# A change to a kernel

A Trainium2 kernel in raw Bass. Each change is traced through the code before it is run; then its result is given, and at the end why.

## The inputs

From the reference program:

~~~python
D_MODEL = 1024
BATCH = 1
SEQ = 512
DEPTH = 1
DEC_BATCH = 8
DEC_SEQ = 1
PAST_LEN = 4096
PAGE_SIZE = 128
N_META = 16
RWKV_WIDTH = D_MODEL // 2
RWKV_HEAD_DIM = 64
RWKV_HEADS = RWKV_WIDTH // RWKV_HEAD_DIM
DECAY_LORA = 64
AAA_LORA = 64
GATE_LORA = 128
SHIFT_WIDTH = 3 * RWKV_WIDTH + DECAY_LORA + AAA_LORA + GATE_LORA
LNX_EPS = 64e-5
RET_WIDTH = D_MODEL // 2
RET_HEADS = 4
RET_KEY_DIM = RET_WIDTH // RET_HEADS
RET_VAL_DIM = RET_WIDTH // RET_HEADS
RET_CHUNK = 128
ROPE_BASE = 10000.0
IN_WIDTH = SHIFT_WIDTH + 4 * RET_WIDTH + 2 * D_MODEL
N_GROUPS = 4
EXPERTS_PER_GROUP = 4
N_EXPERTS = N_GROUPS * EXPERTS_PER_GROUP
TOP_K = 2
EXPERT_FF = 256
RMS_EPS = 1e-6
kernel_name = "rwkv7_retention_hier_moe_step"
F32 = jnp.float32
_drawn_inputs = setup_inputs
def setup_inputs(seed: int = 0) -> dict:
    key = jax.random.key(seed)
    ks = jax.random.split(key, 40)
    n = lambda i, shape, s: jax.random.normal(ks[i], shape, F32) * s
    L = DEPTH
    return {
        'x_prompt': n(0, (BATCH, SEQ, D_MODEL), 1.0),
        'x_sample': n(1, (DEC_BATCH, DEC_SEQ, D_MODEL), 1.0),
        'state_wkv': n(2, (L, DEC_BATCH, RWKV_HEADS, RWKV_HEAD_DIM, RWKV_HEAD_DIM), 1.0),
        'state_shift': n(3, (L, DEC_BATCH, SHIFT_WIDTH), 1.0),
        'state_ret': n(4, (L, DEC_BATCH, RET_HEADS, RET_KEY_DIM, RET_VAL_DIM), 0.5),
        'meta_tokens': n(5, (N_META, D_MODEL), 1.0),
        'norm1_g': 1.0 + n(6, (L, D_MODEL), 0.05),
        'w_in': n(7, (L, D_MODEL, IN_WIDTH), D_MODEL ** -0.5),
        'shift_mu': jax.random.uniform(ks[8], (L, SHIFT_WIDTH), F32),
        'decay_w0': jax.random.uniform(ks[9], (L, RWKV_WIDTH), F32, -6.0, 1.0),
        'decay_up': n(10, (L, DECAY_LORA, RWKV_WIDTH), 0.1),
        'aaa_a0': n(11, (L, RWKV_WIDTH), 0.1),
        'aaa_up': n(12, (L, AAA_LORA, RWKV_WIDTH), 0.5 * AAA_LORA ** -0.5),
        'gate_up': n(13, (L, GATE_LORA, RWKV_WIDTH), GATE_LORA ** -0.5),
        'k_k': 0.85 + n(14, (L, RWKV_WIDTH), 0.05),
        'k_a': 1.0 + n(15, (L, RWKV_WIDTH), 0.05),
        'r_k': n(16, (L, RWKV_HEADS, RWKV_HEAD_DIM), 0.1),
        'lnx_w': 1.0 + n(17, (L, RWKV_WIDTH), 0.05),
        'lnx_b': n(18, (L, RWKV_WIDTH), 0.01),
        'w_branch_a': n(19, (L, RWKV_WIDTH, D_MODEL), RWKV_WIDTH ** -0.5),
        'w_branch_b': n(20, (L, RET_WIDTH, D_MODEL), RET_WIDTH ** -0.5),
        'w_out': n(21, (L, D_MODEL, D_MODEL), D_MODEL ** -0.5),
        'norm2_g': 1.0 + n(22, (L, D_MODEL), 0.05),
        'router_group_w': n(23, (L, D_MODEL, N_GROUPS), D_MODEL ** -0.5),
        'router_group_b': n(24, (L, N_GROUPS), 0.01),
        'router_expert_w': n(25, (L, D_MODEL, N_EXPERTS), D_MODEL ** -0.5),
        'router_expert_b': n(26, (L, N_EXPERTS), 0.01),
        'expert_w_gate': n(27, (L, N_EXPERTS, D_MODEL, EXPERT_FF), D_MODEL ** -0.5),
        'expert_w_up': n(28, (L, N_EXPERTS, D_MODEL, EXPERT_FF), D_MODEL ** -0.5),
        'expert_w_down': n(29, (L, N_EXPERTS, EXPERT_FF, D_MODEL), EXPERT_FF ** -0.5),
        'final_norm_g': 1.0 + n(30, (D_MODEL,), 0.05),
    }
def setup_inputs(seed=0):
    import zlib
    import numpy as np
    out = dict(_drawn_inputs(seed))
    spreads = {}
    factors = {'lnx_b': 5.41, 'router_group_b': 7.312, 'router_expert_b': 8.0}
    for name, (base, spread) in spreads.items():
        noise = np.random.default_rng([zlib.crc32(name.encode()), seed]).standard_normal(out[name].shape)
        drawn = base * np.exp(spread * noise) if base else spread * noise
        out[name] = jnp.asarray(drawn.astype(out[name].dtype))
    for name, factor in factors.items():
        out[name] = (out[name] * factor).astype(out[name].dtype)
    return out
~~~

## The kernel

This version passes the check below. Parts that the changes do not touch are left out, as marked.

~~~python
import math
from contextlib import ExitStack
import numpy as np
import concourse.bass as bass
from concourse import mybir
F32 = mybir.dt.float32
I32 = mybir.dt.int32
BF16 = mybir.dt.bfloat16
ALU = mybir.AluOpType
ACT = mybir.ActivationFunctionType
AX = mybir.AxisListType
P = 128
D = 1024
KD = D // P
META, SEQ, NB = 16, 512, 8
TP = META + SEQ
T = TP + NB
# ... lines 18 to 30 left out
TT = (T + P - 1) // P
# ... lines 32 to 34 left out
NPASS = NE * CAP // P
NWE = 6
UNUSED = 4096
LATE = 3
# ... lines 39 to 121 left out
def order():
# ... lines 123 to 220 left out
    def norms(g):
# ... lines 222 to 304 left out
def hybrid_step(nc, I, O):
    with ExitStack() as ctx:
        E = ctx.enter_context
        sem_names = set()
        def sem(name):
            assert name not in sem_names
            sem_names.add(name)
            return E(nc.semaphore(name))
        NARENA = 51840
        arena = E(nc.sbuf_tensor("arena", [P, NARENA], F32))
        top = [0]
        def at(n, *dims, start=None):
            if start is None:
                start = top[0]
                top[0] += n
            assert start + n <= NARENA, (start, n)
            a = arena[:, start:start + n]
            if len(dims) == 2:
                return a.rearrange("p (a b) -> p a b", a=dims[0])
            if len(dims) == 3:
                return a.rearrange("p (a b c) -> p a b c", a=dims[0], b=dims[1])
            if len(dims) == 4:
                return a.rearrange("p (a b c d) -> p a b c d", a=dims[0], b=dims[1], c=dims[2])
            return a
# ... lines 329 to 340 left out
        base = top[0]
# ... lines 342 to 354 left out
        top[0] = base
# ... lines 356 to 371 left out
        top[0] = raw0
# ... lines 373 to 393 left out
        top[0] = max(top[0], raw0 + 4096 + 6144)
# ... lines 395 to 399 left out
        lnx_eps = at(1)
        dummy = at(1)
# ... lines 402 to 414 left out
        ident, bones, ones, perm = cc("ident"), cc("bones"), cc("ones"), cc("perm")
        psum = E(nc.psum_tensor("psum", [P, 4096], F32))
        def bank(b, n=512, rows=P):
            return psum[0:rows, 512 * b:512 * b + n]
# ... lines 419 to 487 left out
        def job_ps(step, n=HT, rows=P):
            return bank(SLOT[step][0], n, rows)
# ... lines 490 to 507 left out
        def bc(a, n):
            return a.unsqueeze(len(a.shape)).broadcast_to(list(a.shape) + [n])
        def pairs(a):
            return a.unsqueeze(1).broadcast_to([a.shape[0], NP] + list(a.shape[1:]))
        a0, a1, u_gone = base + KD * KD * P, base + KD * KD * P + 6144, vec_end + 6144
        we = [at(6144, start=x) for x in (a0, a1, base, mg0, vec_end, raw0 + 4096)]
        assert a0 + 6144 * 2 <= raw0 + 4096 and raw0 + 4096 + 6144 <= mg0
        w_gu = [x[:, 0:4096].rearrange("p (k f) -> p k f", k=KD) for x in we]
        w_dn = [x[:, 4096:6144].rearrange("p (f d) -> p f d", f=2) for x in we]
        x2t = at(TT * D, TT, D, start=raw0 + 4096)
        xf = at(TT * D, TT, D, start=vec_end)
        late = at(LATE * D, LATE, D, start=raw0 + 4096)
        top[0] = a1 + 6144
# ... lines 521 to 523 left out
        assert top[0] <= raw0 + 4096
        yo = at(2 * D, 2, D, start=base + 6144)
        assert base + 6144 + 2 * D <= a0
        fin = [yo[:, 0, :], yo[:, 1, :], at(D, start=vec_end + TT * D)]
        assert (TT + 1) * D <= 6144
        junk = at(D, start=mg0 + 6144)
        assert mg0 + 6144 + D <= mg0 + 2 * KD * T
        top[0] = mg0 + 6144 + D
# ... lines 532 to 548 left out
        assert top[0] <= mg0 + 2 * KD * T
        top[0] = u_gone
        g_row = at(D)
        ug0 = top[0]
# ... lines 553 to 558 stand in the diff
        quad = at(20)
        bias = at(20)
        lg = at(TT * 20, TT, 20)
        ll = at(NS * 4, NS, 4)
        gt = at(NS * 16, NS, 4, 4)
        eq = at(NS * 16, NS, 4, 4)
        mx = at(NS)
        ssq = at(TT)
# ... lines 567 to 573 stand in the diff
        onehot = E(nc.sbuf_tensor("onehot", [P, 2, TT, P], BF16))
        to_pass = E(nc.sbuf_tensor("to_pass", [P, 2 * TT, 2, NPASS], BF16))
        w_pass = E(nc.sbuf_tensor("w_pass", [P, 2 * TT, 3, NPASS], BF16))
# ... lines 577 to 580 left out
        eps2 = E(nc.sbuf_tensor("eps2", [P, 1], F32))
        fs = E(nc.sbuf_tensor("fs", [P, TT + LATE + 1], F32))
        rs = E(nc.sbuf_tensor("rs", [P, TT + LATE], F32))
        u2_dram = nc.dram_tensor("u2_rows", [T, D], F32, kind="Internal").ap()
        x2_dram = nc.dram_tensor("x2_rows", [T, D], F32, kind="Internal").ap()
# ... lines 586 to 589 left out
        d_ld = sem("d_ld")
# ... lines 591 to 607 left out
        def rows_of(t):
            return LASTT if t == TT - 1 else P
        def u2_rows(t):
            return (yo if t // 2 == 1 else u2b)[0:rows_of(t), t % 2, :]
        def load_gu(eng, i):
            eng.dma_start(we[i % NWE][:, 0:4096], I["w_gu"][expert_at(i)]).then_inc(s_we[i % NWE], 16)
        def load_dn(eng, i):
            eng.dma_start(we[i % NWE][:, 4096:6144], I["w_dn"][expert_at(i)]).then_inc(s_wd[i % NWE], 16)
# ... lines 616 to 618 left out
        def route(dve, v, run, tt):
            dve.wait_ge(d_rt, 2)
            run(v.reciprocal(rstd[:, 2:TT], rstd[:, 2:TT]), d_rc)
            dve.wait_ge(d_lg, 1)
            for t in range(TT):
                n = rows_of(t)
                run(v.scalar_tensor_tensor(lg[0:n, t, :], bank(6, 512, n)[:, 20 * t:20 * t + 20], rstd[0:n, t:t + 1],
                                           bias[0:n], ALU.mult, ALU.add))
            run(v.tensor_copy(ll[:, 0:TT, :], lg[:, :, 0:4]))
            run(v.tensor_copy(ll[:, TT:NS, :].rearrange("p (t g) e -> p t (g e)", t=TT), lg[:, :, 4:20]))
            run(v.tensor_reduce(mx, ll, AX.X, ALU.max))
            me = bc(ll, 4)
# ... lines 631 to 633 left out
            tt(ll, ll, bc(mx, 4), ALU.subtract, s=d_ll)
            tt(eq, eq, cc("tie", 4, 4).unsqueeze(1).broadcast_to([P, NS, 4, 4]))
            tt(gt, gt, eq, ALU.add)
            run(v.tensor_reduce(rank, gt, AX.X, ALU.add))
            run(v.tensor_scalar(ga, rank[:, 0:TT, :], 0.5, None, ALU.is_lt))
            tt(ga, ga, bc(cc("valid"), 4))
            gax = bc(ga.rearrange("p t g -> p (t g)"), 4)
            for i in range(2):
                fv = ff[:, i].rearrange("p t (g e) -> p (t g) e", g=NG)
                run(v.scalar_tensor_tensor(fv, rank[:, TT:NS, :], float(i), gax, ALU.is_equal, ALU.mult))
            tt(selb[:, :, :], ff[:, 0], ff[:, 1], ALU.add, s=d_sel)
            tt(tq, ff, cc("code").unsqueeze(1).unsqueeze(1).broadcast_to([P, 2, TT, NE]))
            run(v.tensor_reduce(first, tq, AX.X, ALU.add))
# ... lines 647 to 649 left out
            run(v.tensor_reduce(place, tq, AX.X, ALU.add))
            run(v.tensor_reduce(cnt[:, 0:1], bank(7)[:, NE * TT:NE * TT + NE], AX.X, ALU.max))
            tt(cnt[:, 1:ROUNDS], cnt[:, 0:1].broadcast_to([P, ROUNDS - 1]), cc("more"), ALU.is_gt)
            run(v.tensor_reduce(cnt[:, 6:7], cnt[:, 1:ROUNDS], AX.X, ALU.add))
            run(v.tensor_scalar(n_rounds[:, :], cnt[:, 6:7], 1.0, None, ALU.add), d_n)
# ... lines 655 to 657 left out
        def _(sp):
            def half_of_x(hf):
                for k in range(0, KD, 2):
                    sp.dma_start(u[:, k:k + 2, cols(hf)], I["x"][:, k:k + 2, cols(hf)]).then_inc(s_x[hf][k // 2], 16)
            half_of_x(0)
            half_of_x(1)
            sp.dma_start(con[:, 0:NFIRST], I["con"][:, 0:NFIRST]).then_inc(s_load, 16)
            sp.dma_start(vec, I["vec"]).then_inc(s_load, 16)
            def tables():
                for dst, src in ((con[:, NFIRST + P:NKEEP], I["con"][:, NFIRST + P:NKEEP]), (con1, I["con"][:, NKEEP:NCON]), (shs, I["sh0"]), (up_wa, I["up_wa"]),
                                 (up_g, I["up_g"])):
                    sp.dma_start(dst, src).then_inc(s_load2, 16)
            def weights(i):
# ... lines 671 to 675 left out
                sp.dma_start(wt[:, i % NW, 0:nk, :], I["w_" + KINDS[kind]][m]).then_inc(s_w[i % NW], 16)
            for i in range(len(WTILES)):
                if i == 2:
                    tables()
                if i == NW:
                    sp.dma_start(s_new, I["rets0"]).then_inc(s_rets, 16)
                if i == 14 + NW:
                    sp.wait_ge(s_sn, RH)
                    sp.wait_ge(s_roq, RH)
                    sp.dma_start(O["rets"], s_new).then_inc(s_out, 16)
                if i == 15 + NW:
                    for h in range(RH):
                        job_read(sp, ("j_rst", h))
                    sp.dma_start(O["retp"], ret_st).then_inc(s_out, 16)
                if i == 16 + 8:
                    sp.wait_ge(s_ph, 1)
                    sp.dma_start(ws, I["wkv0"]).then_inc(s_sld, 16)
                weights(i)
                if i == WIDX[("j_bb", 7, 0)] + NW:
                    job_done(sp, ("j_bb", 7, 1))
                    sp.dma_start(w_ba[0], I["w_ba"][0:4].rearrange("m p k c -> p m k c")).then_inc(s_ba[0], 16)
            sp.wait_ge(s_st, NCH + 1)
            sp.wait_ge(s_ps, 2 * NCH)
            sp.dma_start(w_ba[1], I["w_ba"][4:8].rearrange("m p k c -> p m k c")).then_inc(s_ba[1], 16)
            sp.dma_start(O["wkvp"], st[:, NCH % 2]).then_inc(s_out, 16)
            sp.wait_ge(s_raw, SHIFT_TILES)
            sp.dma_start(O["shift"], sh).then_inc(s_out, 16)
            sp.wait_ge(s_ws, NP)
            sp.dma_start(O["wkvs"], ws).then_inc(s_out, 16)
            sp.wait_ge(s_ys, NP)
            for i in range(2):
                m = slice(4 * i, 4 * i + 4)
                sp.dma_start(w_out[:, m], I["w_out"][m].rearrange("m p k c -> p m k c")).then_inc(s_wo[i], 16)
                if i == 0:
                    for q in range(2):
                        job_done(sp, ("j_proj", GA0 + 7, q))
                    sp.dma_start(u, I["x"]).then_inc(s_xr, 16)
                    for dst, src in ((wr[:, :, 0:20], I["w_r"]), (bias, I["b_r"])):
                        sp.dma_start(dst, src).then_inc(d_ld, 16)
            sp.wait_ge(s_out, 16 * 5)
# ... lines 716 to 721 stand in the diff
                sp.wait_ge(d_xc, t + 1)
                sp.dma_start(x2_dram[t * P:t * P + rows_of(t), :], x2t[0:rows_of(t), t, :]).then_inc(d_x2w, 16)
            def u2_out(t):
                sp.wait_ge(d_u2, t + 1)
                sp.dma_start(u2_dram[t * P:t * P + rows_of(t), :], u2_rows(t)).then_inc(d_u2w[t % 2], 16)
# ... lines 727 to 735 left out
        def _(pe):
# ... lines 737 to 759 left out
            for step in STEPS:
# ... lines 761 to 781 left out
                elif kind in ("j_vt", "j_kt", "j_t4"):
# ... lines 783 to 787 left out
                    else:
                        pe.wait_ge(s_kq, ROPES.index(("j_rope", RH + h, 1)) + 1)
# ... lines 790 to 809 left out
                elif kind == "rs_b":
                    h = step[1]
                    pe.wait_ge(s_sn, h + 1)
                    pe.wait_ge(s_kq, ROPES.index(("j_rope", h, 1)) + 1)
# ... lines 814 to 823 left out
                elif kind == "j_score":
# ... lines 825 to 827 left out
                    pe.wait_ge(s_kq, ROPES.index(("j_rope", RH + h, 1)) + 1)
# ... lines 829 to 857 left out
                elif kind == "j_lora":
# ... lines 859 to 861 left out
                    rows = {"w": slice(0, 64), "a": slice(64, P), "g": slice(0, P)}[k]
# ... lines 863 to 1114 left out
        def _(act):
            own = [0]
            def run(ins, s=None):
                if s is None:
                    own[0] += 1
                    ins.then_inc(s_act, 1)
                    act.wait_ge(s_act, own[0])
                else:
                    ins.then_inc(s, 1)
# ... lines 1124 to 1127 left out
            for step in STEPS:
# ... lines 1129 to 1184 left out
                elif kind == "j_orms":
                    _, h, hf = step
                    job_done(act, step)
                    f(tmp[:, h, cols(hf)], job_ps(step), ACT.Sqrt, scale=1.0 / P, bias=eps, s=free)
                elif kind == "lora_in":
# ... lines 1190 to 1192 left out
                    f(gd, gd, ACT.Sigmoid, s=s_lin)
                elif kind == "j_lora":
# ... lines 1195 to 1198 left out
                    else:
                        f((ly if k == "w" else b_f)[:, p, cols(hf)], job_ps(step), ACT.Sigmoid,
                          bias=vv("w0" if k == "w" else "a0", p), s=free)
                elif kind == "j_kkn":
                    job_done(act, step)
                    f(tmp[:, step[1], cols(step[2])], job_ps(step), ACT.Sqrt, s=free)
                elif kind == "wk_e":
# ... lines 1206 to 1214 left out
                    f(ep[:, c % 2, :, 1:w + 1], ly[:, :, t0:t0 + w], ACT.Exp, scale=-DECAY, s=s_e)
                    f(en[:, :, 0:w], ly[:, :, t0:t0 + w], ACT.Exp, scale=DECAY, s=s_e)
                    if c == 0:
                        f(wsmp, ly[:, :, TP:T], ACT.Exp, scale=-DECAY, s=s_sw)
# ... lines 1219 to 1245 left out
                elif kind == "j_mean":
                    job_read(act, step)
                    f(un(tmp, step[1]), un(ly, step[1]), ACT.Square, s=s_vsd)
                elif kind == "j_var":
                    job_done(act, step)
                    n0, _, c0, c1 = VAR[step[1]]
                    if step[1] == 2:
                        f(un(tmp, n0), job_ps(step, NP * (c1 - c0)).rearrange("t (p k) -> t p k", p=NP), ACT.Sqrt,
                          scale=1.0 / 64, bias=lnx_eps, s=free)
                    else:
                        f(tmp[:, 0, c0:c1], job_ps(step, c1 - c0), ACT.Sqrt, scale=1.0 / 64, bias=lnx_eps, s=free)
                elif kind == "x2":
                    act.wait_ge(s_out, 16 * 5)
                    act.wait_ge(d_x, 1)
                    for t in range(2):
                        f(x2t[:, t, :], psum[:, 1024 * (t + 1):1024 * (t + 2)], s=d_xc)
                    act.wait_ge(d_lt, 1)
                    act.wait_ge(d_ld, 48)
                    f(logt[:, cols(0)], bank(6, HT), s=d_ltc)
                    act.wait_ge(d_xc, 2)
                    for t in range(2):
                        f(junk, x2t[:, t, :], ACT.Square, accum_out=ssq[:, t:t + 1], s=d_ss)
                        act.wait_ge(d_ss, t + 1)
                    f(rstd[:, 0:2], ssq[:, 0:2], ACT.Sqrt, scale=1.0 / D, bias=eps2[:, :], s=d_rt)
                    act.wait_ge(d_rc, 1)
                    for t in range(2):
                        f(u2_rows(t), x2t[:, t, :], ACT.Copy, scale=rstd[:, t:t + 1], s=d_u2)
                elif kind == "route":
# ... lines 1274 to 1276 left out
                    for t in range(2, TT):
                        act.wait_ge(d_x, 2 if t < TT - 1 else 3)
                        n = rows_of(t)
                        f(junk[0:n], src[t - 2], ACT.Square, accum_out=ssq[0:n, t:t + 1], s=d_ss)
                        act.wait_ge(d_ss, t + 1)
                    f(rstd[:, 2:TT], ssq[:, 2:TT], ACT.Sqrt, scale=1.0 / D, bias=eps2[:, :], s=d_rt)
                    act.wait_ge(d_rc, 2)
                    act.wait_ge(d_u2w[0], 16)
                    for t in range(2, TT):
                        n = rows_of(t)
                        f(u2_rows(t), src[t - 2], ACT.Copy, scale=rstd[0:n, t:t + 1], s=d_u2)
                    for t in range(2, TT):
                        n = rows_of(t)
# ... lines 1290 to 1293 left out
        def _(dve):
# ... lines 1295 to 1297 left out
            def run(ins, s=None):
                s = s_dve if s is None else s
                counts[s.name] = counts.get(s.name, 0) + 1
                ins.then_inc(s, 1)
                if s.name in alone:
                    dve.wait_ge(s, counts[s.name])
# ... lines 1304 to 1306 left out
            def tt(out, a, b, op=ALU.mult, s=None):
# ... lines 1308 to 1315 left out
            run(v.memset(lnx_eps, LNX_EPS))
            nsig = 0
            for step in STEPS:
# ... lines 1319 to 1325 left out
                elif kind == "j_norm":
# ... lines 1327 to 1330 left out
                    run(v.reciprocal(tmp[:, 1, cols(hf)], tmp[:, 0, cols(hf)]))
                    for k in range(KD):
                        x = u[:, k, cols(hf)]
                        stt(x, x, vv("norm1_g", k), tmp[:, 1, cols(hf)], ALU.mult, ALU.mult, s=s_u)
# ... lines 1335 to 1530 left out
                elif kind in ("sm_a", "j_sk", "sm_b", "j_sv", "sm_c", "sm_y", "j_sy", "sm_d"):
# ... lines 1532 to 1554 left out
                    elif kind == "sm_d":
                        job_read(dve, ("j_sy", p))
                        run(v.tensor_reduce(ly[:, p, TP:T], a2, AX.X, ALU.add), s_ys)
                    else:
                        ps = job_ps(step, 512).rearrange("k (b v) -> k b v", b=NB)
# ... lines 1560 to 1566 left out
                elif kind == "j_mean":
                    n = step[1]
                    job_done(dve, step)
                    stt(un(ly, n), un_ps(kind, n), -1.0 / 64, un(ly, n), ALU.mult, ALU.add, s=free)
                elif kind == "ln_r":
# ... lines 1572 to 1575 left out
                    if g == 2:
                        run(v.reciprocal(un(tmp, n0), un(tmp, n0)))
                    else:
                        x = tmp[:, 0, c0 + i * (c1 - c0) // 2:c0 + (i + 1) * (c1 - c0) // 2]
                        run(v.reciprocal(x, x), s_rc if i else None)
                elif kind == "j_bc":
# ... lines 1582 to 1584 left out
                    for p in range(p0, p1):
                        y = ly[:, p, c0:c1]
                        run(v.scalar_tensor_tensor(y, y, vv("lnw", p), un_ps(kind, n)[:, p - p0, :], ALU.mult, ALU.mult),
                            free if p == p1 - 1 else None)
                elif kind in ("ln_w", "ln_b"):
# ... lines 1590 to 1593 left out
                    for q in [p] if n < 6 else range(p, p1):
                        x, y = tmp[:, q, c0:c1], ly[:, q, c0:c1]
                        if kind == "ln_w":
                            stt(y, y, vv("lnw", q), x, ALU.mult, ALU.mult)
# ... lines 1598 to 1617 left out
                elif kind == "rt_in":
                    run(v.memset(eps2[:, :], EPS))
                    run(v.tensor_scalar(lost[:, :], cc("valid"), -4096.0, 4096.0, ALU.mult, ALU.add))
                    run(v.memset(ssq, 1.0))
                    run(v.memset(lg, 0.0))
                    run(v.memset(cnt, 0.0))
                    run(v.tensor_copy(trib[:, :], cc("tri")))
                    run(v.tensor_copy(oneb[:, :], ones))
                    dve.wait_ge(d_ld, 48)
# ... lines 1627 to 1632 stand in the diff
                elif kind == "x2":
                    dve.wait_ge(d_rt, 1)
                    run(v.reciprocal(rstd[:, 0:2], rstd[:, 0:2]), d_rc)
# ... lines 1636 to 1660 left out
        z_add = [sem(f"z_add{j}") for j in range(LATE)]
        z_half = sem("z_half")
        q_dh = sem("q_dh")
        z_hs = sem("z_hs")
        z_hb = sem("z_hb")
# ... lines 1666 to 1672 stand in the diff
        z_y = sem("z_y")
        z_out = [sem(f"z_out{i}") for i in range(2)]
        BLOCK = 32
        EVERY = 16 * NPASS // 2
        ADDS = [16 * len(range(q, NPASS - LATE, 2)) for q in range(2)]
        SUMS = NPASS - LATE
        def blocks(e):
            x = [(P * e + BLOCK * c) // CAP for c in range(P // BLOCK)]
            if x[0] == x[1] and x[2] == x[3]:
# ... lines 1682 to 1687 stand in the diff
            return 16 * len(range(b, NE, NWE))
        assert LATE == 3
        def hht(e):
# ... lines 1691 to 1694 left out
        with nc.Fori(0, rounds) as r:
            def at_least(eng, s, per, n):
                assert n > 0
                eng.wait_ge(s, r * per + n)
            with nc.Block() as block:
                @block.sync
                def _(sp):
# ... lines 1702 to 1714 left out
                            at_least(sp, q_dn, NPASS, last_pass(i - 1 - NWE) + 1)
                            load_dn(sp, i - 1)
                    for q in range(2):
# ... lines 1718 to 1730 stand in the diff
                    at_least(sp, z_back, 16 * LATE, 16 * LATE)
                    sp.nop(nofuse=True)
                    at_least(sp, z_out[0], 48, 48)
                    at_least(sp, z_out[1], 32, 32)
# ... lines 1735 to 1739 left out
                def _(pool):
                    def then(s, per, n):
                        at_least(pool, s, per, n)
                        pool.nop(nofuse=True)
# ... lines 1744 to 1749 left out
                    then(q_id, 1, 1)
                    for e in range(2):
                        gather(e)
                    for e in range(2):
                        then(q_tr, NPASS, e + 1)
                        gather(e + 2)
                    pool.wait_ge(d_x2w, 16 * TT)
                    for e in range(NPASS):
                        if e + 4 < NPASS:
                            then(q_tr, NPASS, e + 3)
# ... lines 1760 to 1762 left out
                        then(q_yo, SUMS, e + 1)
                        pool.indirect_dma_start(x2_dram, bass.IndirectOffsetOnAxis(ap=ids[:, e:e + 1], axis=0),
                                                yo[:, e % 2, :], None, bounds_check=T - 1, oob_is_err=False,
# ... lines 1766 to 1771 stand in the diff
                                                bass.IndirectOffsetOnAxis(ap=ids[:, e:e + 1], axis=0),
                                                bounds_check=T - 1, oob_is_err=False).then_inc(z_in, 16)
                    then(z_in, 16 * LATE, 16 * LATE)
                    for t in range(TT):
                        then(z_x[t], 16, 16)
                    def back(j):
                        if j == LATE - 1:
                            then(z_half, 1, 1)
                        then(z_add[j], 1, 1)
                        e = FIRST_LATE + j
# ... lines 1782 to 1793 stand in the diff
                @block.tensor
                def _(pe):
                    mm = nc.tensor.matmul
                    def to_channels(e):
# ... lines 1798 to 1800 left out
                        for k in range(KD):
                            last = nc.tensor.transpose(psum[:, P * k:P * (k + 1)], ug[:, e % 2, P * k:P * (k + 1)], ident)
# ... lines 1803 to 1826 left out
                    def hidden_in(e):
# ... lines 1828 to 1830 left out
                        for f in range(2):
                            last = nc.tensor.transpose(bank(4)[:, P * f:P * f + P], hh[:, P * f:P * f + P], ident)
# ... lines 1833 to 1862 left out
                    for i in range(NPASS):
# ... lines 1864 to 1870 left out
                        if 0 < i < NPASS - 2:
                            down(i - 1)
                        if i == NPASS - 3:
# ... lines 1874 to 1879 stand in the diff
                def _(act):
                    a = nc.scalar.activation
                    def gate(i):
# ... lines 1883 to 1885 left out
                        a(sig, bank(2 + i % 2, FF), ACT.Sigmoid).then_inc(q_sig, 1)
                    def hidden_out(e):
                        at_least(act, q_ht, NPASS, e + 1)
                        if e == NPASS - 1:
                            at_least(act, q_dn, NPASS, e - 1)
                        a(hht(e).rearrange("p f t -> p (f t)"), bank(4, 256), ACT.Copy).then_inc(q_hte, 1)
                    def rows_out(e):
                        at_least(act, q_dn, NPASS, e + 1)
                        if e == 0:
                            at_least(act, q_ws, 1, 1)
                        if e >= 2:
# ... lines 1897 to 1950 stand in the diff
                    a(junk[:, 512:1024], x[:, 512:1024], ACT.Square, scale=D ** -0.5,
                      accum_out=fs[:, TT + LATE - 1:TT + LATE]).then_inc(z_ss, 1)
                    at_least(act, z_hb, 1, 1)
                    at_least(act, z_ss, TT + LATE, TT + LATE)
                    a(rs[:, TT + LATE - 1:TT + LATE], fs[:, TT + LATE - 1:TT + LATE], ACT.Sqrt,
                      bias=fs[:, TT + LATE:TT + LATE + 1]).then_inc(z_rt, 1)
                @block.vector
                def _(dve):
# ... lines 1959 to 1961 left out
                    def rows_in(e):
                        at_least(dve, q_tr, NPASS, e + 1)
                        tt(ue[:, e % 2], psum[:, 0:1024].rearrange("p (k t) -> p k t", k=KD),
                           bc(vec[:, o2:o2 + KD], P), ALU.mult, q_ue)
                    steps = [0]
                    def run(ins):
                        steps[0] += 1
                        ins.then_inc(q_dv, 1)
                        at_least(dve, q_dv, NDV, steps[0])
                    def mul(out, x, y):
                        run(v.tensor_tensor(out, x, y, ALU.mult))
# ... lines 1973 to 1976 left out
                    run(v.tensor_scalar(off, place, CAP - 0.5, 4096.0, ALU.is_ge, ALU.mult))
                    run(v.tensor_tensor(d_f, d_f, off, ALU.add))
                    run(v.tensor_tensor(ge, bc(d_f, NPASS + 1), edges, ALU.is_ge))
                    run(v.tensor_reduce(row, ge[:, :, :, 1:NPASS], AX.X, ALU.add))
                    run(v.scalar_tensor_tensor(row, row, -float(P), d_f, ALU.mult, ALU.add))
                    run(v.tensor_tensor(is_pass, ge[:, :, :, 0:NPASS], ge[:, :, :, 1:NPASS + 1], ALU.subtract))
                    for i in range(2):
                        tt(onehot[:, i], cc("slot").unsqueeze(1).broadcast_to([P, TT, P]), bc(row[:, i], P),
                           ALU.is_equal, q_oh)
                        if i == 0:
                            tt(to_pass[:, :, :, :], flat.unsqueeze(2).broadcast_to([P, 2 * TT, 2, NPASS]),
                               bc(cc("split", 2 * TT, 2), NPASS), ALU.mult, q_tp)
                    at_least(dve, q_pid, 1, 1)
                    run(v.tensor_copy(slot_in, bank(5, 2 * NPASS).rearrange("p (a n) -> p a n", a=2)))
                    run(v.scalar_tensor_tensor(id_f, slot_in[:, 1, :], float(P), slot_in[:, 0, :], ALU.mult, ALU.add))
                    v.tensor_scalar(ids[:, :], id_f, float(UNUSED), None, ALU.add).then_inc(q_id, 1)
                    run(v.scalar_tensor_tensor(place, off, -2.0, place, ALU.mult, ALU.add))
                    run(v.tensor_scalar(place, place, 8192.0 - CAP, None, ALU.add))
                    dve.wait_ge(d_ex, 1)
                    run(v.tensor_reduce(sm[:, 0:TT], ex[:, 0:TT, :], AX.X, ALU.add))
                    run(v.tensor_scalar(sel, rank[:, TT:NS, :], 1.5, None, ALU.is_lt))
                    mul(exs, ex[:, TT:NS, :], sel)
                    run(v.tensor_reduce(sm[:, TT:NS], exs, AX.X, ALU.add))
                    run(v.reciprocal(sm, sm))
                    mul(gw, ga, bc(sm[:, 0:TT], 4))
                    mul(exs, exs, bc(sm[:, TT:NS], 4))
                    mul(wts.rearrange("p t (g e) -> p (t g) e", g=NG), exs, bc(gw.rearrange("p t g -> p (t g)"), 4))
                    mul(tq, ff, wts.unsqueeze(1).broadcast_to([P, 2, TT, NE]))
                    run(v.tensor_reduce(c_w, tq, AX.X, ALU.add))
# ... lines 2006 to 2011 left out
                    tt(w_pass[:, :, :, :], flat.unsqueeze(2).broadcast_to([P, 2 * TT, 3, NPASS]), bc(c_b[:, :, :], NPASS),
                       ALU.mult, q_wp)
                    def hidden(e):
                        at_least(dve, q_sig, NPASS, e + 1)
                        if e:
                            at_least(dve, q_ht, NPASS, e)
                        b = bank(2 + e % 2)
# ... lines 2019 to 2034 stand in the diff
                        o = 512 * down_bank(e)
                        v.scalar_tensor_tensor(late[:, j, :], psum[:, o:o + 1024], w_s[:, e:e + 1], late[:, j, :], ALU.mult,
                                               ALU.add).then_inc(z_add[j], 1)
                    for i in range(NPASS - 1):
# ... lines 2039 to 2041 left out
                        if i == 0:
                            at_least(dve, q_wsp, 1, 1)
                            v.tensor_reduce(w_s, bank(5)[:, 3 * NPASS:6 * NPASS].rearrange("p (a n) -> p n a", a=3),
                                            AX.X, ALU.add).then_inc(q_ws, 1)
                        if i < NPASS - 2:
                            rows_in(i + 1)
                    assert steps[0] == NDV, steps[0]
                    normed(0)
                    normed(1)
                    hidden(NPASS - 1)
                    at_least(dve, z_in, 16 * LATE, 16 * LATE)
# ... lines 2053 to 2060 stand in the diff
                        v.scalar_tensor_tensor(x, bank(6 + q), w_s[:, NPASS - 1:NPASS], x, ALU.mult,
                                               ALU.add).then_inc(z_add[LATE - 1] if q else z_half, 1)
# ... lines 2063 to 2070 stand in the diff
    xs = np.concatenate([x["meta_tokens"], x["x_prompt"][0], x["x_sample"][:, 0]], 0)
    out["x"] = c(xs.T.reshape(KD, P, T).transpose(1, 0, 2))
    out["con"] = constants()
# ... lines 2074 to 2078 left out
    def tiles(w):
        return c(w.reshape(w.shape[0] // P, P, w.shape[1] // P, P).transpose(2, 1, 0, 3))
# ... lines 2081 to 2088 left out
    out["w_dn"] = c(x["expert_w_down"][0].reshape(16, 2, P, D).transpose(0, 2, 1, 3).reshape(16, P, 2048))
    out["w_r"] = c(np.concatenate([x["router_group_w"][0], x["router_expert_w"][0]], 1).reshape(KD, P, 20).transpose(1, 0, 2))
    out["b_r"] = c(np.broadcast_to(np.concatenate([x["router_group_b"][0], x["router_expert_b"][0]]), (P, 20)))
    out["gfrow"] = c(np.broadcast_to(x["final_norm_g"], (P, D)))
# ... lines 2093 to 2102 left out
OUTS = {"y": (T, D), "wkvp": (P, NP, 64), "shift": (P, SHIFT_TILES, 9), "retp": (P, RH, P),
        "wkvs": (P, NP, NB, 64), "rets": (P, RH, NB, P)}
def kernel(**inputs):
# ... lines 2106 to 2109 left out
    ins = {n: nc.dram_tensor(f"in_{n}", a.shape, F32, kind="ExternalInput").ap() for n, a in arrays.items()}
# ... lines 2111 to 2115 left out
    return (y[None, META:TP], y[TP:T, None], o["wkvp"], o["shiftp"], o["retp"], o["wkvs"], o["shifts"], o["rets"])
~~~

## The check

Each version is built for the chip and then run in the instruction-level simulator with its race detector on. The run must end, and the outputs must be finite and agree with the reference within bounds. A version can fail by a data race, a semaphore race, a deadlock, NaN or inf, wrong values, a read of memory that it has not written, or a refusal by the build. The simulator fills memory that was never written with NaN and refuses most reads of bytes that still belong to an earlier tile.

## Change 1, to the kernel above

~~~diff
--- before.py
+++ after.py
@@ -553,6 +553,9 @@
         ug = at(2 * D, 2, D)
         ue = at(2 * D, 2, KD, P)
         assert top[0] <= base
+        blk = at(P)
+        g_smp = at(D // 16)
+        assert top[0] <= base
         top[0] = ug0
         wr = at(KD * 32, KD, 32)
         logt = at(T)
@@ -567,7 +570,7 @@
         rstd = at(TT)
         cnt = at(8)
         u2b = at(2 * D, 2, D)
-        assert top[0] <= base, top[0] - base
+        assert top[0] <= ug0 + 4 * D
         oneb = E(nc.sbuf_tensor("oneb", [P, P], BF16))
         trib = E(nc.sbuf_tensor("trib", [P, P], BF16))
         selb = E(nc.sbuf_tensor("selb", [P, TT, NE], BF16))
@@ -716,6 +719,7 @@
             for hf in range(2):
                 job_read(sp, ("j_ba", 7, hf))
             sp.dma_start(g_row, I["gfrow"]).then_inc(d_ld, 16)
+            sp.dma_start(g_smp, I["gfrow"][0:NB].rearrange("b (q c) -> (b q) c", q=16)).then_inc(d_ld, 16)
             for i in range(2):
                 load_expert(sp, i)
             def x2_out(t):
@@ -1627,6 +1631,9 @@
                     o2 = VEC["norm2_g"]
                     run(v.memset(wr[:, :, 20:32], 0.0))
                     tt(quad, ident[:, 0:20], ident[:, 32:52], ALU.add)
+                    run(v.tensor_reduce(cnt, ident.rearrange("p (a b) -> p a b", a=NB), AX.X, ALU.add))
+                    run(v.tensor_copy(blk.rearrange("p (a b) -> p a b", a=NB), bc(cnt, P // NB)))
+                    run(v.memset(cnt, 0.0))
                     for i in range(2, 4):
                         tt(quad, quad, ident[:, 32 * i:32 * i + 20], ALU.add)
                     tt(wr[:, :, 0:20], wr[:, :, 0:20], bc(vec[:, o2:o2 + KD], 20), s=d_wr)
@@ -1666,7 +1673,7 @@
         z_back = sem("z_back")
         z_late = [sem(f"z_late{j}") for j in range(LATE)]
         z_x = [sem(f"z_x{t}") for t in range(TT)]
-        z_sq = sem("z_sq")
+        z_smp = sem("z_smp")
         z_ss = sem("z_ss")
         z_rt = sem("z_rt")
         z_rc = sem("z_rc")
@@ -1682,6 +1689,14 @@
                 return [(slice(64 * c, 64 * c + 64), x[2 * c]) for c in range(2)]
             return [(slice(BLOCK * c, BLOCK * c + BLOCK), x[c]) for c in range(P // BLOCK)]
         FIRST_LATE = NPASS - LATE
+        SQUARED = [0, 1, 4, 2, 3, TT, TT + 1, TT + 2]
+        NORMED = [0, 1, 2, 3, 4, TT, TT + 1, TT + 2]
+        def bulk(t):
+            return xf[:, t, :] if t < TT - 1 else xf[:, t, 0:D // 16]
+        def bulk_rows(rows, t):
+            if t < TT - 1:
+                return rows[META + t * P:META + (t + 1) * P, :]
+            return rows[TP:T, :].rearrange("b (q c) -> (b q) c", q=16)
         def last_pass(i):
             return (CAP * (i + 1) - 1) // P
         def loads_of(b):
@@ -1718,13 +1733,11 @@
                         at_least(sp, q_yd[q], ADDS[q], ADDS[q])
                         sp.nop(nofuse=True)
                     for t in range(TT):
-                        n = rows_of(t)
-                        sp.dma_start(xf[0:n, t, :], x2_dram[t * P:t * P + n, :]).then_inc(z_x[t], 16)
+                        sp.dma_start(bulk(t), bulk_rows(x2_dram, t)).then_inc(z_x[t], 16)
                     for t in range(TT):
-                        at_least(sp, z_y, TT + LATE, t + 1)
+                        at_least(sp, z_y, TT + LATE, NORMED.index(t) + 1)
                         sp.nop(nofuse=True)
-                        n = rows_of(t)
-                        sp.dma_start(O["y"][t * P:t * P + n, :], xf[0:n, t, :]).then_inc(z_out[t % 2], 16)
+                        sp.dma_start(bulk_rows(O["y"], t), bulk(t)).then_inc(z_out[t % 2], 16)
                     for j in range(LATE):
                         at_least(sp, z_late[j], 16, 16)
                     sp.nop(nofuse=True)
@@ -1766,6 +1779,7 @@
                                                 compute_op=ALU.add).then_inc(q_yd[e % 2], 16)
                     for q in range(2):
                         then(q_yd[q], ADDS[q], ADDS[q])
+                    then(z_x[1], 16, 16)
                     for j in range(LATE):
                         e = FIRST_LATE + j
                         pool.indirect_dma_start(late[:, j, :], None, x2_dram,
@@ -1782,12 +1796,14 @@
                         pool.indirect_dma_start(x2_dram, bass.IndirectOffsetOnAxis(ap=ids[:, e:e + 1], axis=0),
                                                 late[:, j, :], None, bounds_check=T - 1,
                                                 oob_is_err=False).then_inc(z_back, 16)
-                    for j in range(LATE):
+                    for j in range(LATE - 1):
                         back(j)
                     then(z_out[0], 48, 48)
                     then(z_out[1], 32, 32)
                     for j in range(LATE):
-                        then(z_y, TT + LATE, TT + j + 1)
+                        if j == 1:
+                            back(LATE - 1)
+                        then(z_y, TT + LATE, NORMED.index(TT + j) + 1)
                         e = FIRST_LATE + j
                         pool.indirect_dma_start(O["y"], bass.IndirectOffsetOnAxis(ap=ids[:, e:e + 1], axis=0), fin[j], None,
                                                 bounds_check=T - 1, oob_is_err=False).then_inc(z_late[j], 16)
@@ -1874,6 +1890,8 @@
                             to_channels(NPASS - 1)
                     down(NPASS - 3)
                     hidden_in(NPASS - 1)
+                    at_least(pe, z_ss, TT + LATE, SQUARED.index(TT - 1) + 1)
+                    mm(bank(5)[:, 6 * NPASS:6 * NPASS + 1], blk, fs[:, TT - 1:TT], start=True, stop=True).then_inc(z_smp, 1)
                     down(NPASS - 2)
                     down(NPASS - 1)
                 @block.scalar
@@ -1897,54 +1915,55 @@
                             at_least(act, q_yd[e % 2], ADDS[e % 2], 16 * (e // 2))
                         o = 512 * down_bank(e)
                         a(yo[:, e % 2, :], psum[:, o:o + 1024], ACT.Copy, scale=w_s[:, e:e + 1]).then_inc(q_yo, 1)
-                    squares = [0]
+                    squares = []
                     def square(t):
-                        x = xf[0:rows_of(t), t, :] if t < TT else late[:, t - TT, :]
-                        n = x.shape[0]
+                        x = bulk(t) if t < TT else late[:, t - TT, :]
                         if t < TT:
                             at_least(act, z_x[t], 16, 16)
                         else:
                             at_least(act, z_add[t - TT], 1, 1)
-                        if squares[0]:
-                            at_least(act, z_ss, TT + LATE, squares[0])
-                        a(junk[0:n], x, ACT.Square, scale=D ** -0.5, accum_out=fs[0:n, t:t + 1]).then_inc(z_ss, 1)
-                        squares[0] += 1
-                    roots = [0]
+                        if squares:
+                            at_least(act, z_ss, TT + LATE, len(squares))
+                        a(junk[:, 0:x.shape[1]], x, ACT.Square, scale=D ** -0.5, accum_out=fs[:, t:t + 1]).then_inc(z_ss, 1)
+                        squares.append(t)
+                        assert squares == SQUARED[:len(squares)]
+                    roots = []
                     def root(t):
-                        n = rows_of(t) if t < TT else P
-                        roots[0] += 1
-                        at_least(act, z_ss, TT + LATE, roots[0])
-                        a(rs[0:n, t:t + 1], fs[0:n, t:t + 1], ACT.Sqrt, bias=eps2[0:n, :]).then_inc(z_rt, 1)
+                        roots.append(t)
+                        assert roots == NORMED[:len(roots)]
+                        if t == TT - 1:
+                            at_least(act, z_smp, 1, 1)
+                        else:
+                            at_least(act, z_ss, TT + LATE, SQUARED.index(t) + 1)
+                        a(rs[:, t:t + 1], bank(5)[:, 6 * NPASS:6 * NPASS + 1] if t == TT - 1 else fs[:, t:t + 1], ACT.Sqrt,
+                          bias=eps2[:, :]).then_inc(z_rt, 1)
                     for i in range(NPASS - 2):
                         gate(i)
                         if i:
                             hidden_out(i - 1)
                             rows_out(i - 1)
-                    tables = [0]
-                    def table(fn):
-                        if tables[0]:
-                            at_least(act, z_sq, 3, tables[0])
-                        a(dummy, eps2[:, :], fn).then_inc(z_sq, 1)
-                        tables[0] += 1
                     gate(NPASS - 2)
                     hidden_out(NPASS - 3)
-                    table(ACT.Sqrt)
+                    a(dummy, eps2[:, :], ACT.Sqrt)
                     for t in range(2):
                         square(t)
                         root(t)
-                    table(ACT.Sigmoid)
+                    a(lnx_eps, eps2[:, :], ACT.Sigmoid)
                     gate(NPASS - 1)
                     hidden_out(NPASS - 2)
-                    table(ACT.Sqrt)
+                    square(4)
                     square(2)
+                    hidden_out(NPASS - 1)
                     root(2)
-                    hidden_out(NPASS - 1)
-                    for t in range(3, TT + 2):
+                    square(3)
+                    root(3)
+                    root(4)
+                    for t in range(TT, TT + LATE - 1):
                         square(t)
                         root(t)
                     x = late[:, LATE - 1, :]
                     at_least(act, z_half, 1, 1)
-                    at_least(act, z_ss, TT + LATE, squares[0])
+                    at_least(act, z_ss, TT + LATE, len(squares))
                     a(junk[:, 0:512], x[:, 0:512], ACT.Square, scale=D ** -0.5,
                       accum_out=fs[:, TT + LATE:TT + LATE + 1]).then_inc(z_hs, 1)
                     at_least(act, z_add[LATE - 1], 1, 1)
@@ -2019,16 +2038,17 @@
                         tt(hh, b[:, 0:FF], sig, ALU.mult, q_h1)
                         at_least(dve, q_h1, NPASS, e + 1)
                         tt(hh, b[:, FF:2 * FF], hh, ALU.mult, q_h)
-                    norms = [0]
+                    norms = []
                     def normed(t):
-                        norms[0] += 1
-                        x = xf[0:rows_of(t), t, :] if t < TT else late[:, t - TT, :]
+                        norms.append(t)
+                        assert norms == NORMED[:len(norms)]
+                        x = bulk(t) if t < TT else late[:, t - TT, :]
                         y = x if t < TT else fin[t - TT]
-                        n = x.shape[0]
-                        at_least(dve, z_rt, TT + LATE, norms[0])
-                        v.reciprocal(rs[0:n, t:t + 1], rs[0:n, t:t + 1]).then_inc(z_rc, 1)
-                        at_least(dve, z_rc, TT + LATE, norms[0])
-                        v.scalar_tensor_tensor(y, x, rs[0:n, t:t + 1], g_row[0:n, :], ALU.mult, ALU.mult).then_inc(z_y, 1)
+                        at_least(dve, z_rt, TT + LATE, len(norms))
+                        v.reciprocal(rs[:, t:t + 1], rs[:, t:t + 1]).then_inc(z_rc, 1)
+                        at_least(dve, z_rc, TT + LATE, len(norms))
+                        v.scalar_tensor_tensor(y, x, rs[:, t:t + 1], g_smp if t == TT - 1 else g_row, ALU.mult,
+                                               ALU.mult).then_inc(z_y, 1)
                     def summed(j):
                         e = FIRST_LATE + j
                         at_least(dve, q_dn, NPASS, e + 1)
@@ -2053,8 +2073,10 @@
                     summed(0)
                     normed(2)
                     normed(3)
+                    normed(4)
+                    normed(TT)
                     summed(1)
-                    normed(4)
+                    normed(TT + 1)
                     for q in range(2):
                         x = late[:, LATE - 1, 512 * q:512 * q + 512]
                         at_least(dve, q_dn if q else q_dh, NPASS if q else 1, NPASS if q else 1)
@@ -2063,8 +2085,7 @@
                     at_least(dve, z_hs, 1, 1)
                     v.tensor_scalar(fs[:, TT + LATE:TT + LATE + 1], fs[:, TT + LATE:TT + LATE + 1], EPS, None,
                                     ALU.add).then_inc(z_hb, 1)
-                    for t in range(TT, TT + LATE):
-                        normed(t)
+                    normed(TT + LATE - 1)
 def host_inputs(x):
     c = np.ascontiguousarray
     out = {}
~~~

### Trace

1. The hunks in order.
 - Layout: new `blk = at(P)` and `g_smp = at(D // 16)` sit above `ue`. The overlay ending in `u2b` is now bounded by `ug0 + 4 * D`.
 - Sync, first part: one more DMA, `g_smp`, increments `d_ld` by 16.
 - Vector `rt_in`: `cnt` and `blk` are built from `ident`.
 - Names: `z_sq` goes, `z_smp` comes; `SQUARED`, `NORMED`, `bulk`, `bulk_rows` are added.
 - Sync, final part: loads and stores of `xf` use rows from META on; sample rows are folded to [128, 64].
 - Pool: a wait on `z_x[1]`; `back(2)` is moved into the output loop.
 - Tensor: a matmul of `blk` by `fs[:, TT-1]` into bank 5.
 - Scalar: new order of squares and roots; `table` replaced by two unsignalled activations.
 - Vector: new order of `normed`; `g_smp` used for t = 4.

2. Layout. T = 16+512+8 = 536, TT = 5. `ug` takes 2D = 2048 words and `ue` takes 2·8·128 = 2048, so `blk` starts at `ug0 + 4096` and `g_smp` at `ug0 + 4224`, ending at `ug0 + 4288`. Does the overlay from `ug0` cover them? `assert top[0] <= ug0 + 4 * D` stops it at `ug0 + 4096`. The second `assert top[0] <= base` bounds the new tiles. Whether the sums fit depends partly on omitted widths, and no overflow is shown.

3. `blk`. `ident` viewed as [128, 8, 16] and reduced along X gives `cnt[p, a] = 1` when p//16 = a. The copy broadcasts each group over 16 columns, so `blk[p, m] = 1` when p//16 = m//16. It is symmetric, so `lhsT` needs no transposing. `cnt` is then cleared again. The plain `run` default in this stretch uses `s_dve`; whether that name is in `alone` is in an omitted line.

4. Row folding. Rows 528..535 become partition 16b + q with 64 columns. `g_smp` comes from 8 copies of the row folded alike, so partition 16b + q holds g[64q : 64q+64]. The squares carry scale D**-0.5, and the block sum over 16 partitions gives the mean over 1024 columns. Tiles 0..3 cover rows 16..527, so nothing below row 16 is stored by the bulk path; the host returns `y[None, META:TP]`, which starts at 16. The values agree.

5. The shared semaphore of the new load. Which increments reach `d_ld`? The printed list is `((wr[:, :, 0:20], I["w_r"]), (bias, I["b_r"]))`, 16 each, then `g_row`, 16, and now `g_smp`, 16. Before the change the total was 48; now it is 64. The waits printed are `act.wait_ge(d_ld, 48)` in step `x2` and `dve.wait_ge(d_ld, 48)` in `rt_in`. Neither is altered, and no hunk adds a wait for 64.
 Could 48 still mean the first three? `g_row` and `g_smp` are issued back to back on sync with no wait between. The Trainium skill's page on DMA says that completion is not FIFO per issuing engine and that with two DMAs in flight on one semaphore a later one's early increments can fill the count. So `wr` 16 + `bias` 16 + `g_row` 4 + `g_smp` 12 = 48 is a legal state, with part of `g_row` still to land. The wait that used to demand the whole total can now be met by different increments. Nothing orders the fourth DMA after the waits. The suspicion stands.

6. The reader of `g_smp`. `normed(4)` reads `g_smp` after `z_rt` and `z_rc`, both of which come from the scalar and vector engines. Does either chain include this DMA's completion? `z_smp` follows `blk` and `fs`, and `z_x[4]` follows the `x2_dram` load. Neither counts `d_ld`. No printed line waits for the sixty-fourth increment. The read comes much later than the wait in step 5.

7. Bank 5. The matmul writes column 6·NPASS. The last earlier reader of bank 5 is `w_s`, signalled by `q_ws`, which `rows_out(0)` waits for before any evacuation. The matmul stands after `hidden_in(NPASS-1)` and after `z_ss` ≥ 3. `square(4)` is the third entry of `SQUARED`, and the scalar engine gets there after `hidden_out(NPASS-1-1)`, well beyond `rows_out(0)`. The scalar read of the bank follows `z_smp`. This closes.

8. Possible cycle. Tensor waits for `square(4)`, which needs `z_x[4]`; sync issues that after `q_yd` reaches `ADDS`, whose last row block is NPASS-4. `down(NPASS-4)` is issued at i = NPASS-3 and `rows_out(NPASS-4)` is the last in the scalar loop, so it does not depend on the waiting matmul. `hidden_out(NPASS-1)` needs `q_dn` ≥ NPASS-2, given by `down(NPASS-3)`, issued earlier. No cycle.

9. Counts. `z_ss` gets 0,1,4,2,3,TT,TT+1 = 7, then the last one = 8 = TT+LATE. `z_rt` and `z_y` also reach 8 in `NORMED` order: 0,1,2,3,4,TT,TT+1,TT+2. Vector calls match it.

10. Pool. `z_out` 48 and 32 need bulk outputs 0..4, hence `z_y` 5, which vector supplies before the last sums. `late0` waits for `z_y` 6. `back(2)` then waits for `z_half` and `z_add[2]`, which vector gives after `normed(TT+1)`, with no need of pool output. The final sync wait `z_back` 48 is still supplied by three `back` calls. This closes.

11. The activations into `dummy` and `lnx_eps` write scratch; the last printed reader of `lnx_eps` as a bias is `j_var`, earlier on the same engine. Nothing fails there.

12. Weighing. Arithmetic, counts and order of the final part hold together. The fault is in the first part: `d_ld` now has 64 increments while both waits ask for 48, with `g_row` and `g_smp` in flight together. It exists on every schedule and is met before the later read of `g_smp`. The forecast is a semaphore race at the wait for 48.

Verdict before the run: it fails with a semaphore race (chance of passing: 4 in 100).

### Result

The version failed with a semaphore race.

~~~text
SemaphoreRace: DVE (I-7502) waits for semaphore $191 d_ld >= 48, which can be met by SP (I-198) (incremented it to 16), SP (I-199) (incremented it to 32), SP (I-204) (incremented it to 48) and also by SP (I-199) (incremented it to 32), SP (I-204) (incremented it to 48), SP (I-205) (incremented it to 64): on hardware the wait may pass after either.
~~~

## Trying a fix

Step 5 found this. The message's SP increments are the `d_ld` loads, likely `wr`, `bias` and `g_row` (I-198, I-199, I-204) with the new `g_smp` as I-205 reaching 64. DVE's wait for 48, and its scalar twin, must ask for 64; that also orders step 6's read.

~~~diff
--- before.py
+++ after.py
@@ -1265,5 +1265,5 @@
                         f(x2t[:, t, :], psum[:, 1024 * (t + 1):1024 * (t + 2)], s=d_xc)
                     act.wait_ge(d_lt, 1)
-                    act.wait_ge(d_ld, 48)
+                    act.wait_ge(d_ld, 64)
                     f(logt[:, cols(0)], bank(6, HT), s=d_ltc)
                     act.wait_ge(d_xc, 2)
@@ -1628,5 +1628,5 @@
                     run(v.tensor_copy(trib[:, :], cc("tri")))
                     run(v.tensor_copy(oneb[:, :], ones))
-                    dve.wait_ge(d_ld, 48)
+                    dve.wait_ge(d_ld, 64)
                     o2 = VEC["norm2_g"]
                     run(v.memset(wr[:, :, 20:32], 0.0))
~~~

At 64 every increment of `d_ld` is needed, so no smaller set of loads can meet either wait, and `normed(4)` comes after the vector wait. Sync issues `g_smp` straight after `g_row` with no new wait between, so no cycle arises. The risks are a wait on `d_ld` in a left-out line, an earlier user of the bytes of `g_smp`, or a fault in the reordered final part. Steps 7 to 10 found none there. Chance of passing: 88 in 100.

The patched version passed the check.

The pass confirms that 64 removes the race and that no later fault showed in the simulator; the patched version was not run on a chip. The patch cures the fault: both waits now need all four loads. It gives up an overlap, since both engines now wait for `g_smp`, which is first read in `normed(4)`. A semaphore of its own for `g_smp` would keep that overlap. The two hunks were run only together, so neither is proven alone.

## Why change 1 failed

In the passing kernel 48 was the full total of `d_ld`, so each wait required every load. The Trainium skill's DMA page gives the rule: completion is not FIFO per issuing engine, and with DMAs in flight sharing a semaphore, a later one's engine increments can fill the count. A chip could be harmed: Vector multiplies `wr` soon after its wait, possibly before it has landed. That harm on a chip is not run.

The trace in hindsight. The forecast was right. Step 5 decided it; the message gives whole-DMA combinations where the step used partial increments. The message does not report the read of `g_smp` in step 6. In the patched version `dve.wait_ge(d_ld, 64)` comes before `normed(4)` on Vector. Step 2 left the space sums open, step 3 left `alone` open, and step 8 rests on a Tensor loop of which some lines are left out; the pass of the patched version, with the same layout and order, settles these for the build and the simulator only.

To carry over. When a DMA is added on a semaphore that other loads share, recount its total and compare every wait on it: a wait below the total, with all the DMAs possibly in flight, no longer proves that any particular one has landed. A wait below the total stays safe where the added load is ordered after the wait, or after the increments that the wait counts.
